# A change to a kernel

A Trainium2 kernel in Tile. Each change is traced through the code before it is run; then its result is given, and at the end why.

## The inputs

From the reference program:

~~~python
D_MODEL = 1024
BATCH = 1
SEQ = 1024
DEPTH = 1
MIX_WIDTH = D_MODEL
HEAD_DIM = 64
N_HEADS = (MIX_WIDTH // 2) // HEAD_DIM
N_KV_HEADS = 2
ATTN_WIDTH = N_HEADS * HEAD_DIM
KV_WIDTH = N_KV_HEADS * HEAD_DIM
CONV_CH = MIX_WIDTH - ATTN_WIDTH
CONV_GROUPS = CONV_CH // HEAD_DIM
CONV_W = 31
IN_WIDTH = ATTN_WIDTH + 2 * KV_WIDTH + 2 * CONV_CH
Q_BLOCK = 128
GRID_W = 64
ROPE_THETA = 10000.0
ROPE_AXIS_DIM = HEAD_DIM // 2
N_KEYS = 128
N_EXPERTS = N_KEYS * N_KEYS
PEER_HEADS = 8
PEER_DQ = 256
PEER_TOPK = 16
TOKEN_CHUNK = 128
EPS = 1e-6
kernel_name = "hybrid_conv_gqa_peer_encoder"
_drawn_inputs = setup_inputs
def setup_inputs(seed: int = 0) -> dict:
    key = jax.random.key(seed)
    ks = jax.random.split(key, 16)
    f32 = jnp.float32
    nrm = lambda k, shp, sc: jax.random.normal(k, shp, f32) * sc
    return {
        "x": nrm(ks[0], (BATCH, SEQ, D_MODEL), 1.0),
        "norm1_g": 1.0 + nrm(ks[1], (D_MODEL,), 0.02),
        "w_in": nrm(ks[2], (D_MODEL, IN_WIDTH), D_MODEL ** -0.5),
        "q_norm_g": 1.0 + nrm(ks[3], (HEAD_DIM,), 0.02),
        "k_norm_g": 1.0 + nrm(ks[4], (HEAD_DIM,), 0.02),
        "conv_dw": nrm(ks[5], (CONV_W, 1, CONV_CH), CONV_W ** -0.5),
        "conv_b": nrm(ks[6], (CONV_CH,), 0.01),
        "conv_ln_g": 1.0 + nrm(ks[7], (CONV_CH,), 0.02),
        "conv_ln_b": nrm(ks[8], (CONV_CH,), 0.01),
        "w_out": nrm(ks[9], (MIX_WIDTH, D_MODEL), MIX_WIDTH ** -0.5),
        "norm2_g": 1.0 + nrm(ks[10], (D_MODEL,), 0.02),
        "peer_wq": nrm(ks[11], (D_MODEL, PEER_HEADS * PEER_DQ), D_MODEL ** -0.5),
        "peer_keys": nrm(ks[12], (2, N_KEYS, PEER_DQ // 2), (PEER_DQ // 2) ** -0.5),
        "peer_u": nrm(ks[13], (N_EXPERTS, D_MODEL), D_MODEL ** -0.5),
        "peer_v": nrm(ks[14], (N_EXPERTS, D_MODEL), 0.3),
        "final_g": 1.0 + nrm(ks[15], (D_MODEL,), 0.02),
    }
def setup_inputs(seed=0):
    import zlib
    import numpy as np
    out = dict(_drawn_inputs(seed))
    spreads = {}
    factors = {'norm1_g': 3.265,
     'q_norm_g': 8.0,
     'k_norm_g': 8.0,
     'conv_b': 14.269,
     'conv_ln_g': 11.79,
     'conv_ln_b': 23.676,
     'norm2_g': 9.994,
     'final_g': 8.215}
    for name, (base, spread) in spreads.items():
        noise = np.random.default_rng([zlib.crc32(name.encode()), seed]).standard_normal(out[name].shape)
        drawn = base * np.exp(spread * noise) if base else spread * noise
        out[name] = __import__('jax').numpy.asarray(drawn.astype(out[name].dtype))
    for name, factor in factors.items():
        out[name] = (out[name] * factor).astype(out[name].dtype)
    return out
~~~

## The kernel

This version passes the check below. Parts that the changes do not touch are left out, as marked.

~~~python
from contextlib import ExitStack
import numpy as np
import concourse.bass as bass
import concourse.tile as tile
from concourse import mybir
import concourse._compat as _compat
def _warn_once_fixed(msg, *args, **kwargs):
    kwargs.pop("level", None)
_compat.warn_once_per_call_stack = _warn_once_fixed
_compat.log.warn_once_per_call_stack = _warn_once_fixed
try:
    import concourse.bass as _b
    _b.log.warn_once_per_call_stack = _warn_once_fixed
except Exception:
    pass
F32 = mybir.dt.float32
F32R = mybir.dt.float32r
BF = mybir.dt.bfloat16
I32 = mybir.dt.int32
U32 = mybir.dt.uint32
AF = mybir.ActivationFunctionType
ALU = mybir.AluOpType
AX = mybir.AxisListType
PSUM = bass.MemoryType.PSUM
RIGHT = "right"
DRAM = bass.MemoryType.DRAM
P = 128
D = 1024
T = 1024
NT = T // P
DC = D // P
NH = 8
HD = 64
CW = 31
PAD = (CW - 1) // 2
NCT = 4
PH = 8
NK = 128
KK = 16
EPS = 1e-6
NEG = -3.4028234663852886e38
NB = [KK // (a + 1) for a in range(KK)]
NCAND = sum(NB)
NG = 3
TB = 32
GCH = 4
NPERS = 4
K0 = 40
WIN = 2
NVI = 5
KW = 3.5
KB = 1.6
MAN = True
NROW = 5
# ... lines 55 to 60 stand in the diff
    V, A, G, PE, SY = nc.vector, nc.scalar, nc.gpsimd, nc.tensor, nc.sync
    def f(ap):
        return ap.bitcast(F32)
    def bc(ap, n, axis):
        s = list(ap.shape)
        return ap.unsqueeze(axis).to_broadcast(s[:axis] + [n] + s[axis:])
    def row(name):
        a = I[name]
        return bass.AP(tensor=a.tensor, offset=a.offset, ap=[[0, P], [1, a.shape[-1]]])
    def chain(*gens):
        for g_ in gens:
            yield from g_
    const = ctx.enter_context(tc.tile_pool(name="const", bufs=1))
    small = ctx.enter_context(tc.tile_pool(name="small", bufs=4))
    dram = ctx.enter_context(tc.tile_pool(name="dram", bufs=1, space=DRAM))
    ident = const.tile([P, P], F32, name="ident")
    SY.dma_start(ident[:], I["ident"])
    ones = const.tile([P, P], F32, name="ones")
    V.memset(ones[:], 1.0)
    mhalf = const.tile([P, 16], F32, name="mhalf")
    V.memset(mhalf[:], -0.5)
    def rpow(dst, src, n, scale):
        m = small.tile([P, 16], F32, name="rp")
        G.tensor_scalar(m[:, :n], src, scale, EPS, op0=ALU.mult, op1=ALU.add)
        G.tensor_tensor(dst, m[:, :n], mhalf[:, :n], op=ALU.pow)
    def rms_scale(src, junk):
        ss = small.tile([P, 1], F32, name="ss")
        A.activation(junk, src, AF.Square, accum_out=ss[:])
        rs = small.tile([P, 1], F32, name="rs")
        rpow(rs[:], ss[:], 1, 1.0 / D)
        return rs
    def split(hi, lo, src, hi_eng=A, lo_eng=V):
        if hi_eng is A:
            A.copy(hi, src)
        else:
            hi_eng.tensor_copy(hi, src)
        lo_eng.tensor_tensor(lo, src, f(hi), op=ALU.subtract)
    def mm3(ps, ah, al, bh, bl, start, stop):
        PE.matmul(ps, ah, bh, start=start, stop=False)
        PE.matmul(ps, ah, bl, start=False, stop=False)
        PE.matmul(ps, al, bh, start=False, stop=stop)
    with ExitStack() as fr:
        qk = fr.enter_context(tc.tile_pool(name="qk", bufs=1))
        Q = qk.tile([P, NT, NH * HD], F32, name="Q")
        KP = qk.tile([P, 2, T], F32R, name="KP")
        VV = qk.tile([P, NT, 2 * HD], F32, name="VV")
        cw = qk.tile([P, NCT, CW], F32, name="cw")
        cvec = qk.tile([P, 3, NCT], F32, name="cvec")
        y = [qk.tile([P, T], F32, name=f"y{c}") for c in range(NCT)]
# ... lines 110 to 215 stand in the diff
                a = I[nm]
                SY.dma_start(gq[:, 2 * j, :], row(nm))
# ... lines 218 to 288 stand in the diff
            SY.dma_start(dbg["VV"], VV[:])
            for c in range(NCT):
# ... lines 291 to 418 stand in the diff
                if h == NH - 1:
                    rz = small.tile([P, NH], F32, name="rz")
                    V.reciprocal(rz[:], sums_[t][:])
                    mo = b_.tile([P, NH, HD], F32, name="mo", tag="mo", bufs=2)
                    V.tensor_tensor(mo[:], po[:].rearrange("p (h d) -> p h d", d=HD), bc(rz[:], HD, 2), op=ALU.mult)
# ... lines 424 to 442 stand in the diff
    if dbg is not None and "x2" in dbg:
        SY.dma_start(dbg["x2"].rearrange("(t p) d -> p t d", p=P), X[:])
    if dbg is not None and dbg.get("stop") == "front":
        for t in range(NT):
            SY.dma_start(out[t * P:(t + 1) * P, :], X[:, t, :])
        ctx.close()
        return
    ND = NT - NG
    TD = ND * P
    SD = dram.tile([NT, P, 2 * PH, NK], F32, name="SD")
    GD = dram.tile([max(TD // TB, 1), P, NK, TB], F32, name="GD")
    HDm = dram.tile([K0, P, TD], F32, name="HDm")
    HND = dram.tile([max(NG, 1), P, D], F32, name="HND")
    gp = ctx.enter_context(tc.tile_pool(name="gp", bufs=1))
    h_ = ExitStack()
    hp_ = h_.enter_context(tc.tile_pool(name="hnp", bufs=1))
    HN = [hp_.tile([P, DC, TD], F32R, name=f"HN{p}") for p in range(2)]
    u_ = ExitStack()
    tk = u_.enter_context(tc.tile_pool(name="tk", bufs=1))
    up = u_.enter_context(tc.tile_pool(name="up", bufs=1))
    psu = u_.enter_context(tc.tile_pool(name="psU", bufs=1, space=PSUM))
    ge, gg = {}, {}
    iota = tk.tile([P, NK], F32, name="iota")
    SY.dma_start(iota[:], I["iota"])
    keys = up.tile([P, 2, NK], F32, name="keys")
    SY.dma_start(keys[:], I["keysT"])
    HG = [up.tile([P, DC, NG * P], F32R, name=f"HG{p}") for p in range(2)] if NG else None
    def hnorm(t, wp, g2):
        h = wp.tile([P, D], F32, name="hn", tag="hn", bufs=2)
        rs = rms_scale(X[:, t, :], h[:])
        V.scalar_tensor_tensor(h[:], X[:, t, :], rs[:], g2[:], op0=ALU.mult, op1=ALU.mult)
        if t < NG:
            A.dma_start(HND[t], h[:])
        if dbg is not None and "hn" in dbg:
            SY.dma_start(dbg["hn"][t * P:(t + 1) * P, :], h[:])
        dst, o = (HG, t * P) if t < NG else (HN, (t - NG) * P)
        for q4 in range(2):
            pt = psu.tile([P, 4, P], F32, name="ptH", tag="g", bufs=2)
            for j in range(4):
                PE.transpose(pt[:, j, :], h[:, (q4 * 4 + j) * P:(q4 * 4 + j + 1) * P], ident[:])
            split(dst[0][:, q4 * 4:q4 * 4 + 4, o:o + P], dst[1][:, q4 * 4:q4 * 4 + 4, o:o + P], pt[:])
    with tc.tile_pool(name="wp", bufs=1) as wp:
        g2 = wp.tile([P, D], F32, name="g2")
        SY.dma_start(g2[:], row("norm2_g"))
        for t in (*range(NG, NT), *range(NG)):
            hnorm(t, wp, g2)
    gb = u_.enter_context(tc.tile_pool(name="gb", bufs=1))
    cuts = [(a, b) for a, b in (((0, 3), (3, ND - 3)) if ND in (5, 6) else [(a, min(4, ND - a)) for a in range(0, ND, 4)])]
    groups = [(HN, a, NG + a, b) for a, b in cuts] + ([(HG, 0, 0, NG)] if NG else [])
    blocks = [(g, blk) for g in groups for blk in range(2 * PH)]
    wst = {}
    def wload(b):
        if b < len(blocks):
            raw = up.tile([P, DC, P], F32, name="wqr", tag="raw", bufs=2)
            SY.dma_start(raw[:], I["peer_wq"][blocks[b][1]])
            wst["raw", b] = raw
    def wsplit(b):
        if b < len(blocks):
            hi = up.tile([P, DC, P], F32R, name="wqh", tag="uh", bufs=2)
            lo = up.tile([P, DC, P], F32R, name="wql", tag="ul", bufs=2)
            split(hi[:], lo[:], wst.pop(("raw", b))[:], lo_eng=G)
            wst["w", b] = (hi, lo)
    def wmat(b):
        (src, o, t0, n), blk = blocks[b]
        N = n * P
        hi, lo = wst.pop(("w", b))
        pq = psu.tile([P, 2, 512], F32, name="pqT", tag="h", bufs=2)
        for dc in range(DC):
# ... lines 511 to 540 left out
    TT, VI, SS = {}, {}, {}
    def sload(t, hd):
        s_ = tk.tile([P, 2, NK], F32, name="s", tag="s", bufs=3)
        SY.dma_start(s_[:], SD[t, :, 2 * hd:2 * hd + 2, :])
        SS[t, hd] = s_
    def topk1(t, hd):
# ... lines 547 to 550 left out
        s_ = SS.pop((t, hd))
        for half in range(2):
            top16(s_[:, half, :], NK, v[:, half, hd, :], ix[:, half, hd, :])
    def topk2(t):
# ... lines 555 to 558 left out
        cs = tk.tile([P, PH, NCAND], F32, name="cs", tag="cs", bufs=1)
        ci = tk.tile([P, PH, NCAND], F32, name="ci", tag="ci", bufs=1)
        for (dst, src) in ((cs, v), (ci, xf)):
# ... lines 562 to 615 left out
        else:
# ... lines 617 to 621 left out
            pt = psu.tile([P, 3, P], F32, name="ptT", tag="s", bufs=2)
# ... lines 623 to 657 left out
    class Gather:
        def __init__(self):
            self.seq = [(ph, t, k) for t in range(NG) for ph in (0, 1) for k in range(P)]
            self.ni = self.nc = 0
            self.rows = {}
            self.hh, self.aa = {}, {}
# ... lines 664 to 670 left out
        def adv(self, n=1):
            for _ in range(n):
                if self.nc >= len(self.seq):
                    return
                while self.ni < len(self.seq) and self.ni < self.nc + NROW:
                    self.issue()
                ph, t, k = self.seq[self.nc]
                r = self.rows.pop(self.nc)
                self.nc += 1
                if ph == 0:
                    if k == 0:
                        self.h = rp.tile([P, D], F32, name="hng", tag="hng", bufs=1)
                        SY.dma_start(self.h[:], HND[t])
                        self.hh[t] = gp.tile([P, P], F32, name=f"hh{t}")
                    jk = rp.tile([P, D], BF, name="gjk", tag="gjk", bufs=1)
                    V.scalar_tensor_tensor(jk[:], r[:], 1.0, self.h[:], op0=ALU.mult, op1=ALU.mult,
                                           accum_out=self.hh[t][:, k:k + 1])
                    if k == P - 1:
                        aa = gp.tile([P, P], F32, name=f"aa{t}")
                        A.activation(aa[:], self.hh[t][:], AF.Gelu_apprx_tanh)
                        V.tensor_tensor(aa[:], aa[:], gg[t][:], op=ALU.mult)
                        self.aa[t] = aa
                else:
                    V.scalar_tensor_tensor(X[:, t, :], r[:], self.aa[t][:, k:k + 1], X[:, t, :], op0=ALU.mult, op1=ALU.add)
# ... lines 695 to 699 left out
    RAW = {}
    def uload(i, pool, bufs):
        raw = pool.tile([P, DC, P], F32, name="ur", tag="raw", bufs=bufs)
        SY.dma_start(raw[:], I["peer_uT"][i])
        RAW["u", i] = raw
    def usplit(i, pool):
        raw = RAW.pop(("u", i))
# ... lines 707 to 712 left out
        for dc in range(d0, d1):
# ... lines 714 to 734 left out
    def kprefetch():
        n1 = sum(1 for k in klist[:ks["i"]] if k[0] == "1")
# ... lines 737 to 788 left out
    with tc.manual_schedule():
# ... lines 790 to 812 left out
        def ustep():
# ... lines 814 to 816 left out
            sg = ust["seg"]
# ... lines 818 to 848 left out
    rp = ctx.enter_context(tc.tile_pool(name="rp", bufs=1, side=RIGHT))
    with ExitStack() as vs:
        vp = vs.enter_context(tc.tile_pool(name="vp", bufs=1))
        psv = vs.enter_context(tc.tile_pool(name="psV", bufs=1, space=PSUM))
# ... lines 853 to 871 left out
        def vload(i):
            raw = vp.tile([P, D], F32, name="vr", tag="raw", bufs=RB)
            SY.dma_start(raw[:], I["peer_v"][i * P:(i + 1) * P, :])
            RAW["v", i] = raw
        def vsplit(i):
            raw = RAW.pop(("v", i))
# ... lines 878 to 907 left out
        def rotate(w, i):
# ... lines 909 to 913 left out
            pr = psv.tile([P, 512], F32, name="prot", tag="r", bufs=2)
# ... lines 915 to 974 left out
def host_arrays(inputs):
# ... lines 976 to 999 left out
    cs = np.cos(ang.astype(np.float64)).astype(np.float32)
    sn = np.sin(ang.astype(np.float64)).astype(np.float32)
    C = np.concatenate([cs, cs], -1).reshape(T, HD)
    S = np.concatenate([-sn, sn], -1).reshape(T, HD)
# ... lines 1004 to 1016 left out
~~~

## The check

Each version is built for the chip and then run in the instruction-level simulator with its race detector on. The run must end, and the outputs must be finite and agree with the reference within bounds. A version can fail by a data race, a semaphore race, a deadlock, NaN or inf, wrong values, a read of memory that it has not written, or a refusal by the build. The simulator fills memory that was never written with NaN and refuses most reads of bytes that still belong to an earlier tile. Tile gives a tile its slot at its first write; tiles of one tag take their slots in the order in which the code first writes them, while other ready work may be reordered; a deadlock over slots is found when the kernel is built.

## Change 1, to the kernel above

~~~diff
--- before.py
+++ after.py
@@ -55,6 +55,10 @@
 PGAT = 0
 RB = 4
 NACT = 0
+RH = 4
+CP1 = 4
+CP2 = 3
+CV2 = 2
 def peer_block(tc, I, out, dbg=None):
     nc = tc.nc
     ctx = ExitStack()
@@ -110,106 +114,193 @@
         cv = fr.enter_context(tc.tile_pool(name="cv", bufs=4))
         cm_ = fr.enter_context(tc.tile_pool(name="cm", bufs=1))
         hp = [None] * NCT
-        def conv_tile(c):
-            if c < 3:
-                V.tensor_scalar(y[c][:], hp[c][:, 0:T], cw[:, c, 0:1], cvec[:, 0, c:c + 1], op0=ALU.mult, op1=ALU.add)
+        def taps_v(c):
+            V.tensor_scalar(y[c][:], hp[c][:, 0:T], cw[:, c, 0:1], cvec[:, 0, c:c + 1], op0=ALU.mult, op1=ALU.add)
+            yield
+            for w in range(1, CW):
+                V.scalar_tensor_tensor(y[c][:], hp[c][:, w:w + T], cw[:, c, w:w + 1], y[c][:],
+                                       op0=ALU.mult, op1=ALU.add)
                 yield
-                for w in range(1, CW):
-                    V.scalar_tensor_tensor(y[c][:], hp[c][:, w:w + T], cw[:, c, w:w + 1], y[c][:],
-                                           op0=ALU.mult, op1=ALU.add)
+        def taps_p(c):
+            A.activation(y[c][:], hp[c][:, 0:T], AF.Identity, bias=cvec[:, 0, c:c + 1], scale=cw[:, c, 0:1])
+            yield
+            for w in range(1, CW):
+                for o in (0, 512):
+                    m = cm_.tile([P, 512], F32, name="cm", tag="cm", bufs=2)
+                    A.activation(m[:], hp[c][:, w + o:w + o + 512], AF.Copy, scale=cw[:, c, w:w + 1])
+                    G.tensor_tensor(y[c][:, o:o + 512], y[c][:, o:o + 512], m[:], op=ALU.add)
                     yield
-            else:
-                A.activation(y[c][:], hp[c][:, 0:T], AF.Identity, bias=cvec[:, 0, c:c + 1], scale=cw[:, c, 0:1])
-                for w in range(1, CW):
-                    for o in (0, 512):
-                        m = cm_.tile([P, 512], F32, name="cm", tag="cm", bufs=2)
-                        A.activation(m[:], hp[c][:, w + o:w + o + 512], AF.Copy, scale=cw[:, c, w:w + 1])
-                        G.tensor_tensor(y[c][:, o:o + 512], y[c][:, o:o + 512], m[:], op=ALU.add)
-                    yield
-        sides = []
-        class Side:
-            def __init__(self, gen):
-                self.gen, self.done = gen, False
+        class Steps:
+            def __init__(self):
+                self.q = []
+            def add(self, gen):
+                self.q.append(gen)
             def adv(self, n):
-                for _ in range(n):
-                    if not self.done and next(self.gen, "end") == "end":
-                        self.done = True
+                while n > 0 and self.q:
+                    if next(self.q[0], "end") == "end":
+                        self.q.pop(0)
+                    else:
+                        n -= 1
+        ct_v, ct_p = Steps(), Steps()
         with ExitStack() as st:
             a_ = st.enter_context(tc.tile_pool(name="A", bufs=1))
             ps = st.enter_context(tc.tile_pool(name="psA", bufs=2, space=PSUM))
-            g1 = a_.tile([P, D], F32, name="g1")
+            st.enter_context(tc.manual_schedule())
+            g1 = a_.tile([P, D], F32, name="g1", tag="wqkv", bufs=8)
             gq = a_.tile([P, 4, HD], F32, name="gq")
-            HT = [[a_.tile([P, 2, 512], F32R, name=f"HT{p}_{i}", tag="hT", bufs=16) for i in range(8)] for p in range(2)]
+            HT = [[a_.tile([P, 4, 512], F32R, name=f"HT{p}_{i}") for i in range(4)] for p in range(2)]
+            raws = {}
             def hT(p, dc, t0, n):
                 th, o = divmod(t0, 512)
-                return HT[p][th * 4 + dc // 2][:, dc % 2, o:o + n]
-            def prep(t):
-                h = a_.tile([P, D], F32, name="h", tag="h", bufs=2)
-                SY.dma_start(h[:], I["x"][t * P:(t + 1) * P, :])
-                if t == 0:
-                    SY.dma_start(g1[:], row("norm1_g"))
-                jk = a_.tile([P, D], BF, name="jk", tag="jk", bufs=1)
+                return HT[p][th * 2 + dc // 4][:, dc % 4, o:o + n]
+            def load(key):
+                r = a_.tile([P, D], F32, name="h", tag="h", bufs=RH)
+                if key[0] == "x":
+                    SY.dma_start(r[:], I["x"][key[1] * P:(key[1] + 1) * P, :])
+                elif key[0] == "ag":
+                    SY.dma_start(r[:].rearrange("p (c n) -> p c n", c=DC), I["w_ag"][key[1]])
+                else:
+                    SY.dma_start(r[:, :768], I["w_qkv"][:, key[1], :])
+                raws[key] = r
+            order = [("x", 0), ("x", 1), ("ag", 7), ("x", 2), ("ag", 3), ("x", 3), ("x", 4), ("x", 5), ("x", 6), ("x", 7)]
+            order += [("ag", b) for c in (0, 1, 2) for b in (NCT + c, c)]
+            order += [("q", j) for j in range(DC)]
+            ol = dict(i=0)
+            def more(n=1):
+                for _ in range(n):
+                    if ol["i"] < len(order):
+                        load(order[ol["i"]])
+                        ol["i"] += 1
+            def prep_a(t):
+                h = raws[("x", t)]
+                jk = a_.tile([P, D], BF, name="jk", tag="jk", bufs=2)
                 rs = rms_scale(h[:], jk[:])
                 V.scalar_tensor_tensor(h[:], h[:], rs[:], g1[:], op0=ALU.mult, op1=ALU.mult)
+            def prep_b(t):
+                h = raws.pop(("x", t))
+                th, o = divmod(t * P, 512)
                 for q4 in range(2):
-                    pt = ps.tile([P, 4, P], F32, name="ptA", tag="t")
+                    pt = ps.tile([P, 4, P], F32, name="ptA", tag="t", bufs=4)
                     for j in range(4):
                         dc = q4 * 4 + j
                         PE.transpose(pt[:, j, :], h[:, dc * P:(dc + 1) * P], ident[:])
-                    for j in range(2):
-                        dc = q4 * 4 + 2 * j
-                        th, o = divmod(t * P, 512)
-                        split(HT[0][th * 4 + dc // 2][:, :, o:o + P], HT[1][th * 4 + dc // 2][:, :, o:o + P],
-                              pt[:, 2 * j:2 * j + 2, :])
-            PQ = {}
-            def qkv(t):
-                pq = ps.tile([P, 768], F32, name="pq", tag="big")
+                    split(HT[0][th * 2 + q4][:, :, o:o + P], HT[1][th * 2 + q4][:, :, o:o + P], pt[:])
+                more()
+            WAG, WQ, PA = {}, {}, {}
+            def wsplit_ag(b, lo_eng=V):
+                raw = raws.pop(("ag", b))
+                hl = [a_.tile([P, DC, P], F32R, name="wag", tag="wqkv", bufs=8) for _ in range(2)]
+                split(hl[0][:], hl[1][:], raw[:].rearrange("p (c n) -> p c n", c=DC), lo_eng=lo_eng)
+                WAG[b] = hl
+                more()
+            def wsplit_q(j, lo_eng):
+                if j % 2 == 0:
+                    WQ[j // 2] = [a_.tile([P, 2, 768], F32R, name=f"wq{p}{j}", tag="wqkv", bufs=8) for p in range(2)]
+                hl = WQ[j // 2]
+                raw = raws.pop(("q", j))
+                split(hl[0][:, j % 2, :], hl[1][:, j % 2, :], raw[:, :768], lo_eng=lo_eng)
+                more()
+            def ag_mm(c, th, k):
+                if k == 1:
+                    PA[c, th] = ps.tile([P, 2, 512], F32, name="pa", tag="big", bufs=2)
+                w = WAG[k * NCT + c]
                 for dc in range(DC):
-                    for st3 in range(3):
-                        for (n0, n1) in ((0, 512), (512, 768)):
-                            PE.matmul(pq[:, n0:n1], hT((0, 0, 1)[st3], dc, t * P, P),
-                                      WQ[(0, 1, 0)[st3]][dc // 2][:, dc % 2, n0:n1],
-                                      start=dc == 0 and st3 == 0, stop=dc == DC - 1 and st3 == 2)
-                PQ[t] = pq
-            KR = {}
-            def rope_(t):
-                pq = PQ.pop(t)
-                rope = a_.tile([P, 4, HD], F32, name="rope", tag="rope", bufs=2)
-                SY.dma_start(rope[:, 0:2, :], I["rope"][t])
+                    mm3(PA[c, th][:, k, :], w[0][:, dc, :], w[1][:, dc, :],
+                        hT(0, dc, th * 512, 512), hT(1, dc, th * 512, 512), dc == 0, dc == DC - 1)
+            def ag_sg(c, th):
+                sg = a_.tile([P, 512], F32, name="sg", tag="jk", bufs=2)
+                A.activation(sg[:], PA[c, th][:, 1, :], AF.Sigmoid)
+                PA[c, th] = (PA[c, th], sg)
+            def ag_mul(c, th):
+                pa, sg = PA.pop((c, th))
+                if th == 0:
+                    hp[c] = cv.tile([P, T + 2 * PAD], F32, name=f"hp{c}", tag="hp")
+                    V.memset(hp[c][:, :PAD], 0.0)
+                    V.memset(hp[c][:, PAD + T:], 0.0)
+                V.tensor_tensor(hp[c][:, PAD + th * 512:PAD + (th + 1) * 512], pa[:, 0, :], sg[:], op=ALU.mult)
+            PK, PQ, NQ, KR = {}, {}, {}, {}
+            def kv_mm(t, dcs=range(DC)):
+                if dcs[0] == 0:
+                    PK[t] = ps.tile([P, 512], F32, name="pkv", tag="t", bufs=4)
+                for dc in dcs:
+                    for s3 in range(3):
+                        PE.matmul(PK[t][:, :256], hT((0, 0, 1)[s3], dc, t * P, P), WQ[dc // 2][(0, 1, 0)[s3]][:, dc % 2, 512:768],
+                                  start=dc == 0 and s3 == 0, stop=dc == DC - 1 and s3 == 2)
+            def q_mm(t, dcs=range(DC)):
+                if dcs[0] == 0:
+                    PQ[t] = ps.tile([P, 2, 512], F32, name="pq", tag="big", bufs=2)
+                for dc in dcs:
+                    for s3 in range(3):
+                        PE.matmul(PQ[t][:, 0, :], hT((0, 0, 1)[s3], dc, t * P, P), WQ[dc // 2][(0, 1, 0)[s3]][:, dc % 2, 0:512],
+                                  start=dc == 0 and s3 == 0, stop=dc == DC - 1 and s3 == 2)
+            RP = {}
+            def rope_ld(t):
+                r = a_.tile([P, 4, HD], F32, name="rope", tag="rope", bufs=2)
+                SY.dma_start(r[:, 0:2, :], I["rope"][t])
+                RP[t] = r
+            def rope_w(t):
+                r = RP[t]
                 for cs in range(2):
-                    G.tensor_tensor(rope[:, 2 + cs, :], rope[:, cs, :], gq[:, 2 + cs, :], op=ALU.mult)
-                    G.tensor_tensor(rope[:, cs, :], rope[:, cs, :], gq[:, cs, :], op=ALU.mult)
-                sq = a_.tile([P, 640], F32, name="sq", tag="nq", bufs=2)
-                A.activation(sq[:], pq[:, :640], AF.Square)
+                    G.tensor_tensor(r[:, 2 + cs, :], r[:, cs, :], gq[:, 2 + cs, :], op=ALU.mult)
+                for cs in range(2):
+                    G.tensor_tensor(r[:, cs, :], r[:, cs, :], gq[:, cs, :], op=ALU.mult)
+            def norm1(t, src, nh, tag):
+                sq = a_.tile([P, nh * HD], F32, name="sq", tag=tag, bufs=RH if tag == "h" else 3)
+                A.activation(sq[:], src, AF.Square)
                 ss = small.tile([P, 10], F32, name="ss10")
-                V.tensor_reduce(ss[:], sq[:].rearrange("p (h d) -> p h d", d=HD), axis=AX.X, op=ALU.add)
+                V.tensor_reduce(ss[:, :nh], sq[:].rearrange("p (h d) -> p h d", d=HD), axis=AX.X, op=ALU.add)
                 rs10 = small.tile([P, 10], F32, name="rs10")
-                rpow(rs10[:], ss[:], 10, 1.0 / HD)
-                n = a_.tile([P, 10, HD], F32, name="nq", tag="nq", bufs=2)
-                V.tensor_tensor(n[:], pq[:, :640].rearrange("p (h d) -> p h d", d=HD), bc(rs10[:], HD, 2), op=ALU.mult)
-                A.copy(VV[:, t, :], pq[:, 640:768])
-                t2 = a_.tile([P, 10, HD], F32, name="t2", tag="nq", bufs=2)
+                rpow(rs10[:, :nh], ss[:, :nh], nh, 1.0 / HD)
+                NQ[t, nh] = rs10
+            def norm2(t, src, nh, tag, cs, dst):
+                rs10 = NQ.pop((t, nh))
+                rope = RP[t]
+                n = a_.tile([P, nh, HD], F32, name="h", tag=tag, bufs=RH if tag == "h" else 3)
+                V.tensor_tensor(n[:], src.rearrange("p (h d) -> p h d", d=HD), bc(rs10[:, :nh], HD, 2), op=ALU.mult)
+                t2 = a_.tile([P, nh, HD], F32, name="t2", tag=tag, bufs=RH if tag == "h" else 3)
+                for half in range(2):
+                    o = t2[:].rearrange("p h (a b c) -> p h a b c", a=2, b=2)[:, :, :, half, :]
+                    i0 = n[:].rearrange("p h (a b c) -> p h a b c", a=2, b=2)[:, :, :, 1 - half, :]
+                    i1 = rope[:, cs + 1, :].rearrange("p (a b c) -> p a b c", a=2, b=2)[:, :, half, :]
+                    V.tensor_tensor(o, i0, bc(i1, nh, 1), op=ALU.mult)
+                G.tensor_tensor(n[:], n[:], bc(rope[:, cs, :], nh, 1), op=ALU.mult)
+                G.tensor_tensor(dst, n[:], t2[:], op=ALU.add)
+            def k1(t):
+                norm1(t, PK[t][:, 0:128], 2, "nk")
+                A.copy(VV[:, t, :], PK[t][:, 128:256])
+            def k2(t):
                 kr = a_.tile([P, 2, HD], F32, name="kr", tag="kr", bufs=2)
-                for (h0, nh, cs, dst) in ((8, 2, 2, kr[:]), (0, 8, 0, Q[:, t, :].rearrange("p (h d) -> p h d", d=HD))):
-                    nn = n[:, h0:h0 + nh, :]
-                    for half in range(2):
-                        o = t2[:, h0:h0 + nh, :].rearrange("p h (a b c) -> p h a b c", a=2, b=2)[:, :, :, half, :]
-                        i0 = nn.rearrange("p h (a b c) -> p h a b c", a=2, b=2)[:, :, :, 1 - half, :]
-                        i1 = rope[:, cs + 1, :].rearrange("p (a b c) -> p a b c", a=2, b=2)[:, :, half, :]
-                        V.tensor_tensor(o, i0, bc(i1, nh, 1), op=ALU.mult)
-                    G.tensor_tensor(dst, nn, bc(rope[:, cs, :], nh, 1), op=ALU.mult)
-                    G.tensor_tensor(dst, dst, t2[:, h0:h0 + nh, :], op=ALU.add)
+                norm2(t, PK.pop(t)[:, 0:128], 2, "nk", 2, kr[:])
                 KR[t] = kr
-            def ktrans(t):
+            def k3(t):
                 kr = KR.pop(t)
-                pk = ps.tile([P, 4, P], F32, name="pk", tag="t")
                 kd = a_.tile([P, 2, 2, HD], F32, name="kd", tag="kd", bufs=1)
                 V.tensor_copy(kd[:], bc(kr[:], 2, 2))
+                pk = ps.tile([P, 4, P], F32, name="pk", tag="t", bufs=4)
                 for kv in range(2):
                     PE.transpose(pk[:, kv, :], kd[:, kv].rearrange("p a b -> p (a b)"), ident[:])
                 dst = KP[:, :, t * P:(t + 1) * P]
                 A.copy(dst, pk[:, 0:2, :])
                 V.tensor_tensor(dst[HD:], pk[HD:, 0:2, :], f(dst[HD:]), op=ALU.subtract)
+            def q1(t):
+                norm1(t, PQ[t][:, 0, :], 8, "h")
+            def q2(t):
+                norm2(t, PQ.pop(t)[:, 0, :], 8, "h", 0, Q[:, t, :].rearrange("p (h d) -> p h d", d=HD))
+                RP.pop(t)
+            more(2)
+            SY.dma_start(g1[:], row("norm1_g"))
+            more(RH - 2)
+            prep_a(0)
+            prep_a(1)
+            prep_b(0)
+            wsplit_ag(7, G)
+            prep_a(2)
+            prep_b(1)
+            wsplit_ag(3, G)
+            prep_a(3)
+            prep_b(2)
+            prep_a(4)
+            prep_b(3)
             SY.dma_start(cw[:], I["conv_w"])
             SY.dma_start(cvec[:], I["conv_vec"])
             for j, nm in enumerate(["q_norm_g", "k_norm_g"]):
@@ -218,71 +309,102 @@
                 for b4 in range(4):
                     SY.dma_start(gq[:, 2 * j + 1, b4 * 16:b4 * 16 + 16],
                                  bass.AP(tensor=a.tensor, offset=a.offset + (b4 ^ 1) * 16, ap=[[0, P], [1, 16]]))
+            ag_mm(3, 0, 1)
+            prep_a(5)
+            prep_b(4)
+            ag_mm(3, 0, 0)
+            ag_sg(3, 0)
+            prep_a(6)
+            prep_b(5)
+            prep_a(7)
+            prep_b(6)
+            prep_b(7)
+            ag_mul(3, 0)
             V.tensor_scalar(gq[:, 0:2, :], gq[:, 0:2, :], HD ** -0.5, None, op0=ALU.mult)
-            WAG = {}
-            def load_ag(c):
-                w = []
-                for blk in (c, NCT + c):
-                    hl = [a_.tile([P, DC, P], F32R, name="wag", tag="wqkv", bufs=8) for _ in range(2)]
-                    for d0 in range(0, DC, 4):
-                        raw = a_.tile([P, 4, P], F32, name="wr2", tag="wraw", bufs=1)
-                        SY.dma_start(raw[:], I["w_ag"][blk, :, d0:d0 + 4, :])
-                        split(hl[0][:, d0:d0 + 4, :], hl[1][:, d0:d0 + 4, :], raw[:])
-                    w.append(hl)
-                WAG[c] = w
-            def aggate(c):
-                w = WAG.pop(c)
-                hpc = cv.tile([P, T + 2 * PAD], F32, name=f"hp{c}", tag="hp")
-                V.memset(hpc[:, :PAD], 0.0)
-                V.memset(hpc[:, PAD + T:], 0.0)
-                hp[c] = hpc
+            ag_mm(3, 1, 1)
+            wsplit_ag(4, G)
+            ag_mm(3, 1, 0)
+            ag_sg(3, 1)
+            wsplit_ag(0, G)
+            ag_mul(3, 1)
+            WAG.pop(3), WAG.pop(7)
+            ct_v.add(taps_v(3))
+            seq = [0, 1, 2]
+            for ci_, c in enumerate(seq):
+                nb_ = [4 + seq[ci_ + 1], seq[ci_ + 1]] if ci_ < 2 else []
                 for th in range(2):
-                    pa = ps.tile([P, 2, 512], F32, name="pa", tag="big")
-                    for k in range(2):
-                        for dc in range(DC):
-                            mm3(pa[:, k, :], w[k][0][:, dc, :], w[k][1][:, dc, :],
-                                hT(0, dc, th * 512, 512), hT(1, dc, th * 512, 512), dc == 0, dc == DC - 1)
-                    sg = a_.tile([P, 512], F32, name="sg", tag="jk", bufs=1)
-                    A.activation(sg[:], pa[:, 1, :], AF.Sigmoid)
-                    V.tensor_tensor(hpc[:, PAD + th * 512:PAD + (th + 1) * 512], pa[:, 0, :], sg[:], op=ALU.mult)
-            prep(0)
-            load_ag(3)
-            for t in range(1, NT):
-                prep(t)
-            load_ag(0)
-            aggate(3)
-            load_ag(1)
-            side3 = Side(conv_tile(3))
-            side3.adv(8)
-            aggate(0)
-            load_ag(2)
-            sides.append(Side(conv_tile(0)))
-            sides[0].adv(16)
-            side3.adv(8)
-            aggate(1)
-            sides.append(Side(conv_tile(1)))
-            sides[0].adv(16)
-            sides.pop(0)
-            side3.adv(8)
-            aggate(2)
-            sides.append(Side(conv_tile(2)))
-            sides[0].adv(20)
-            side3.adv(100)
-            WQ = [[a_.tile([P, 2, 768], F32R, name=f"wq{p}{j}", tag="wqkv", bufs=8) for j in range(4)] for p in range(2)]
-            for j in range(DC):
-                raw = a_.tile([P, 768], F32, name="wraw", tag="wraw", bufs=1)
-                SY.dma_start(raw[:], I["w_qkv"][:, j, :])
-                split(WQ[0][j // 2][:, j % 2, :], WQ[1][j // 2][:, j % 2, :], raw[:], lo_eng=V if j % 2 == 0 else G)
-            for t in range(NT + 2):
-                if t < NT:
-                    qkv(t)
-                if 0 <= t - 2 < NT:
-                    ktrans(t - 2)
-                if t < NT:
-                    rope_(t)
-                    sides[0].adv(4)
-                    if sides[0].done:
-                        sides.pop(0)
+                    for k in (1, 0):
+                        ag_mm(c, th, k)
+                        if th == 1 and k == 1 and nb_:
+                            wsplit_ag(nb_[0])
+                        if th == 0 and k == 1 and ci_ == 2:
+                            wsplit_q(0, V)
+                            wsplit_q(1, G)
+                        if th == 1 and k == 1 and ci_ == 2:
+                            wsplit_q(2, V)
+                            wsplit_q(3, G)
+                        if th == 1 and k == 0 and nb_:
+                            wsplit_ag(nb_[1])
+                        if k == 0:
+                            ag_sg(c, th)
+                            ct_v.adv(1)
+                            ag_mul(c, th)
+                            ct_v.adv(2)
+                        else:
+                            ct_v.adv(3)
+                        ct_p.adv(CP1)
+                WAG.pop(c), WAG.pop(c + 4)
+                (ct_p if ci_ == 0 else ct_v).add((taps_p if ci_ == 0 else taps_v)(c))
+            lo4, hi4 = range(0, 4), range(4, 8)
+            rope_ld(0)
+            rope_ld(1)
+            for t in (0, 1):
+                kv_mm(t, lo4)
+                q_mm(t, lo4)
+            for j in range(4, 8):
+                wsplit_q(j, V if j % 2 == 0 else G)
+            for t in (0, 1):
+                kv_mm(t, hi4)
+                q_mm(t, hi4)
+            def tile_ew(t):
+                rope_w(t)
+                k1(t)
+                q1(t)
+                k2(t)
+                ct_v.adv(CV2)
+                q2(t)
+                ct_p.adv(CP2)
+                if t + 2 < NT:
+                    rope_ld(t + 2)
+            tile_ew(0)
+            for t in range(2, NT):
+                if t < 6:
+                    kv_mm(t)
+                    k3(t - 2)
+                    q_mm(t)
+                    tile_ew(t - 1)
+                elif t == 6:
+                    kv_mm(6)
+                    k3(4)
+                    tile_ew(5)
+                    kv_mm(7)
+                    k3(5)
+                    q_mm(6)
+                    rope_w(6)
+                    k1(6)
+                    k2(6)
+                    rope_w(7)
+                    k1(7)
+                    k2(7)
+                    k3(6)
+                else:
+                    q1(6)
+                    q_mm(7)
+                    k3(7)
+                    q2(6)
+                    ct_v.adv(2)
+                    q1(7)
+                    q2(7)
         if dbg is not None and "Q" in dbg:
             SY.dma_start(dbg["Q"], Q[:])
             SY.dma_start(dbg["KP"], f(KP[:]))
@@ -291,128 +413,168 @@
                 SY.dma_start(dbg["hp"][c], hp[c][:])
         xp = ctx.enter_context(tc.tile_pool(name="xp", bufs=1, side=RIGHT))
         X = xp.tile([P, NT, D], F32, name="X")
-        for t in range(NT):
-            SY.dma_start(X[:, t, :], I["x"][t * P:(t + 1) * P, :])
         with ExitStack() as st:
             b_ = st.enter_context(tc.tile_pool(name="B", bufs=1))
             ps = st.enter_context(tc.tile_pool(name="psB", bufs=1, space=PSUM))
-            def layernorm_units():
+            st.enter_context(tc.manual_schedule())
+            def side_bank(name):
+                return ps.tile([P, 512], F32, name=name, tag="x", bufs=1)
+            def layernorm_steps():
                 avg = b_.tile([P, P], F32, name="avg")
                 V.memset(avg[:], 1.0 / 512)
                 vv = small.tile([P, NT], F32, name="vv")
                 for th in range(2):
                     s_ = slice(th * 512, th * 512 + 512)
-                    pm = ps.tile([P, 512], F32, name="pm", tag="pt", bufs=3)
+                    yield "p"
+                    pm = side_bank("pm")
                     for c in range(NCT):
                         PE.matmul(pm[:], avg[:], y[c][:, s_], start=c == 0, stop=c == NCT - 1)
-                    for c in range(NCT):
-                        V.tensor_tensor(y[c][:, s_], y[c][:, s_], pm[:], op=ALU.subtract)
-                    yield
                     sqs = []
                     for c in range(NCT):
+                        yield "c" if c % 2 == 0 else "q"
+                        V.tensor_tensor(y[c][:, s_], y[c][:, s_], pm[:], op=ALU.subtract)
                         q_ = b_.tile([P, 512], F32, name="csq", tag="csq", bufs=4)
                         A.activation(q_[:], y[c][:, s_], AF.Square)
                         sqs.append(q_)
-                    pv = ps.tile([P, 512], F32, name="pv", tag="pt", bufs=3)
+                    yield "p"
+                    pv = side_bank("pv")
                     for t4 in range(4):
                         for c in range(NCT):
                             PE.matmul(pv[:, 2 * t4:2 * t4 + 2], sqs[c][:, t4 * P:(t4 + 1) * P], ones[:, 0:2],
                                       start=c == 0, stop=c == NCT - 1)
+                    yield "c"
                     V.tensor_copy(vv[:, th * 4:th * 4 + 4], pv[:, 0:8].rearrange("p (a b) -> p a b", b=2)[:, :, 0])
-                    yield
                 rv = small.tile([P, NT], F32, name="rv")
                 rpow(rv[:], vv[:], NT, 1.0 / 512)
                 for th in range(2):
                     s_ = slice(th * 512, th * 512 + 512)
-                    pr = ps.tile([P, 512], F32, name="pr", tag="pt", bufs=3)
+                    yield "c"
+                    dgs = []
                     for t4 in range(4):
-                        dg = b_.tile([P, P], F32, name="dg", tag="dg", bufs=2)
+                        dg = b_.tile([P, P], F32, name="dg", tag="dg", bufs=4)
                         V.tensor_scalar(dg[:], ident[:], rv[:, th * 4 + t4:th * 4 + t4 + 1], None, op0=ALU.mult)
-                        PE.matmul(pr[:, t4 * P:(t4 + 1) * P], ones[:], dg[:], start=True, stop=True)
+                        dgs.append(dg)
+                    yield "p"
+                    pr = side_bank("pr")
+                    for t4 in range(4):
+                        PE.matmul(pr[:, t4 * P:(t4 + 1) * P], ones[:], dgs[t4][:], start=True, stop=True)
                     for c in range(NCT):
+                        yield "c" if c % 2 == 0 else "q"
                         V.tensor_tensor(y[c][:, s_], y[c][:, s_], pr[:], op=ALU.mult)
+                for th in range(2):
+                    s_ = slice(th * 512, th * 512 + 512)
+                    yield "c"
+                    for c in range(NCT):
                         A.activation(y[c][:, s_], y[c][:, s_], AF.Silu, bias=cvec[:, 2, c:c + 1], scale=cvec[:, 1, c:c + 1])
-                    yield
             WO = {}
-            def load_wo(c, pool, tag, bufs):
+            def wo_load(c):
                 raw = b_.tile([P, D], F32, name="woraw", tag="woraw", bufs=2)
                 SY.dma_start(raw[:], I["w_out"][c])
+                WO[c] = raw
+            def wo_split(c, pool, tag, bufs, lo_eng=G):
                 hl = [pool.tile([P, D], F32R, name=f"wo{c}{p}", tag=tag, bufs=bufs) for p in range(2)]
-                split(hl[0][:], hl[1][:], raw[:], lo_eng=G)
+                split(hl[0][:], hl[1][:], WO[c][:], lo_eng=lo_eng)
                 WO[c] = hl
             def outproj(t, src):
                 mT = [b_.tile([P, 4, P], F32R, name=f"mT{p}", tag=f"mT{p}", bufs=2) for p in range(2)]
                 if src is None:
                     c0 = 4
                     for c in range(NCT):
+                        if c % 2 == 0:
+                            yield "q"
                         split(mT[0][:, c, :], mT[1][:, c, :], y[c][:, t * P:(t + 1) * P])
                 else:
                     c0 = 0
-                    pt = ps.tile([P, 4, P], F32, name="pmT", tag="pt", bufs=3)
+                    yield "p"
+                    pt = ps.tile([P, 4, P], F32, name="pmT", tag="x", bufs=1)
                     for j in range(4):
                         PE.transpose(pt[:, j, :], src[:, j * P:(j + 1) * P], ident[:])
+                    yield "c"
                     split(mT[0][:], mT[1][:], pt[:])
                 for n0 in (0, 512):
-                    po = ps.tile([P, 512], F32, name="pwo", tag="pt", bufs=3)
+                    yield "p"
+                    po = side_bank("pwo")
                     for c in range(4):
                         mm3(po[:], mT[0][:, c, :], mT[1][:, c, :], WO[c0 + c][0][:, n0:n0 + 512], WO[c0 + c][1][:, n0:n0 + 512],
                             c == 0, c == 3)
+                    yield "c"
                     V.tensor_tensor(X[:, t, n0:n0 + 512], X[:, t, n0:n0 + 512], po[:], op=ALU.add)
-                    yield
-            def conv_side():
-                for s_ in sides:
-                    yield from s_.gen
-                yield from layernorm_units()
-                for c in (6, 7):
-                    load_wo(c, cv, "hp", 4)
-                    yield
-                for t in range(NT):
-                    yield from outproj(t, None)
-            for c in (0, 1, 2, 3, 4, 5):
-                load_wo(c, b_, "wo", 12)
-            cside = Side(conv_side())
+            def wo_conv():
+                yield "q"
+                wo_load(6)
+                wo_load(7)
+                yield "q"
+                wo_split(6, cv, "hp", 4)
+                yield "q"
+                wo_split(7, cv, "hp", 4)
             units = [(t, h) for t in range(NT) for h in range(NH)]
-            qT, Pm_, sums_, po_ = {}, {}, {}, {}
+            NU = len(units)
+            QD, qT, Pm_, PT_, sums_, po_, S_ = {}, {}, {}, {}, {}, {}, {}
             pend = []
-            def stage1(t, h):
+            convq = []
+            side = dict(gen=None, need=None, started=False)
+            def slot(s):
+                if side["gen"] is None:
+                    if not pend and not convq:
+                        return
+                    side["gen"] = (pend or convq).pop(0)
+                    side["need"] = next(side["gen"])
+                if side["need"] == s:
+                    side["need"] = next(side["gen"], None)
+                    if side["need"] is None:
+                        side["gen"] = None
+            def qd_copy(g):
+                t, h = units[4 * g]
+                qd = b_.tile([P, 4, 2, HD], F32, name="qd", tag="qd", bufs=2)
+                A.copy(qd[:], bc(Q[:, t, h * HD:(h + 4) * HD].rearrange("p (h d) -> p h d", d=HD), 2, 2))
+                QD[g] = qd
+            def qt_make(g):
+                qd = QD.pop(g)
+                pt = ps.tile([P, 4, P], F32, name="ptq", tag="pt", bufs=2)
+                for j in range(4):
+                    PE.transpose(pt[:, j, :], qd[:, j].rearrange("p a b -> p (a b)"), ident[:])
+                qh = b_.tile([P, 4, P], F32R, name="qh", tag="qh", bufs=2)
+                ql = b_.tile([P, 4, P], F32R, name="ql", tag="ql", bufs=2)
+                split(qh[:], ql[:], pt[:])
+                qT[g] = (qh, ql)
+            def s_mm(u):
+                t, h = units[u]
                 kv = h // (NH // 2)
-                if h % 4 == 0:
-                    ptq = ps.tile([P, 4, P], F32, name="ptq", tag="pt", bufs=3)
-                    qh = b_.tile([P, 4, P], F32R, name="qh", tag="qh", bufs=2)
-                    ql = b_.tile([P, 4, P], F32R, name="ql", tag="ql", bufs=2)
-                    qd = b_.tile([P, 4, 2, HD], F32, name="qd", tag="qd", bufs=2)
-                    A.copy(qd[:], bc(Q[:, t, h * HD:(h + 4) * HD].rearrange("p (h d) -> p h d", d=HD), 2, 2))
-                    for j in range(4):
-                        PE.transpose(ptq[:, j, :], qd[:, j].rearrange("p a b -> p (a b)"), ident[:])
-                    split(qh[:], ql[:], ptq[:])
-                    qT[t, kv] = (qh, ql)
-                if h == 0:
-                    sums_[t] = small.tile([P, NH], F32, name="sums")
-                qh, ql = qT[t, kv]
+                qh, ql = qT[u // 4]
                 S = ps.tile([P, T], F32, name="S", tag="S", bufs=2)
                 for n0 in (0, 512):
                     PE.matmul(S[:, n0:n0 + 512], qh[:, h % 4, :], KP[:, kv, n0:n0 + 512], start=True, stop=False)
                     PE.matmul(S[:, n0:n0 + 512], ql[:, h % 4, :], KP[:, kv, n0:n0 + 512], start=False, stop=True)
+                S_[u] = S
+            def s_exp(u):
+                t, h = units[u]
+                S = S_.pop(u)
+                if h == 0:
+                    sums_[t] = small.tile([P, NH], F32, name="sums")
                 mx = small.tile([P, 1], F32, name="mx")
                 V.tensor_reduce(mx[:], S[:], axis=AX.X, op=ALU.max, negate=True)
                 Pm = b_.tile([P, T], F32, name="Pm", tag="Pm", bufs=2)
                 A.activation(Pm[:], S[:], AF.Exp, bias=mx[:], accum_out=sums_[t][:, h:h + 1])
-                Pm_[t, h] = Pm
-            def stage2(t, h):
-                kv = h // (NH // 2)
-                Pm = Pm_.pop((t, h))
-                if h == 0:
-                    po_[t] = ps.tile([P, NH * HD], F32, name="po", tag="po", bufs=1)
-                po = po_[t]
+                Pm_[u] = Pm
+            def p_tr(u):
+                Pm = Pm_.pop(u)
                 PT = b_.tile([P, NT, P], F32, name="PT", tag="PT", bufs=2)
                 for q4 in range(2):
-                    pt = ps.tile([P, 4, P], F32, name="ptP", tag="pt", bufs=3)
+                    pt = ps.tile([P, 4, P], F32, name="ptP", tag="pt", bufs=2)
                     for j in range(4):
                         PE.transpose(pt[:, j, :], Pm[:, (q4 * 4 + j) * P:(q4 * 4 + j + 1) * P], ident[:])
                     if q4 == 0:
                         A.copy(PT[:, 0:4, :], pt[:])
                     else:
                         V.tensor_copy(PT[:, 4:8, :], pt[:])
+                PT_[u] = PT
+            def pv(u):
+                t, h = units[u]
+                kv = h // (NH // 2)
+                PT = PT_.pop(u)
+                if h == 0:
+                    po_[t] = ps.tile([P, NH * HD], F32, name="po", tag="po", bufs=1)
+                po = po_[t]
                 for kt in range(NT):
                     PE.matmul(po[:, h * HD:(h + 1) * HD], PT[:, kt, :], VV[:, kt, kv * HD:(kv + 1) * HD],
                               start=kt == 0, stop=kt == NT - 1)
@@ -424,19 +586,46 @@
                     if dbg is not None and "att" in dbg:
                         SY.dma_start(dbg["att"][t], mo[:].rearrange("p a b -> p (a b)"))
                     pend.append(outproj(t, mo[:].rearrange("p a b -> p (a b)")))
-            stage1(*units[0])
-            for i in range(len(units)):
-                if i + 1 < len(units):
-                    stage1(*units[i + 1])
-                stage2(*units[i])
-                if pend and units[i][1] in (1, 3):
-                    if next(pend[0], "end") == "end":
-                        pend.pop(0)
-                cside.adv(1)
-            cside.adv(1000)
-            for g_ in pend:
-                for _ in g_:
-                    pass
+            wo_load(0)
+            wo_load(1)
+            for t in range(NT):
+                SY.dma_start(X[:, t, :], I["x"][t * P:(t + 1) * P, :])
+            qd_copy(0)
+            qt_make(0)
+            s_mm(0)
+            s_mm(1)
+            s_exp(0)
+            s_exp(1)
+            for u in range(NU + 1):
+                slot("c")
+                if u < NU:
+                    p_tr(u)
+                g = (u + 4) // 4
+                if u % 4 == 0 and 4 * g < NU:
+                    qd_copy(g)
+                if u + 2 < NU:
+                    s_mm(u + 2)
+                if u % 4 == 1 and 4 * g < NU and (u + 3) // 4 == g:
+                    qt_make(g)
+                slot("p")
+                if u > 0:
+                    pv(u - 1)
+                if u + 2 < NU:
+                    s_exp(u + 2)
+                if u < 6:
+                    wo_split(u, b_, "wo", 12)
+                    if u + 2 < 6:
+                        wo_load(u + 2)
+                ct_v.adv(1)
+                if u % 2 == 0:
+                    ct_p.adv(1)
+                if not ct_v.q and not ct_p.q and not side["started"]:
+                    side["started"] = True
+                    convq += [layernorm_steps(), wo_conv()] + [outproj(t, None) for t in range(NT)]
+                slot("q")
+            while side["gen"] is not None or pend or convq:
+                for s in "cpq":
+                    slot(s)
             if dbg is not None and "y" in dbg:
                 for c in range(NCT):
                     SY.dma_start(dbg["y"][c], y[c][:])
~~~

### Trace

**Step 1. The hunks.**
- Constants `RH`, `CP1`, `CP2`, `CV2`.
- Conv taps: `taps_v`, `taps_p` and a `Steps` queue. They touch `hp`, `y` and tag `cm`. Channel tile 3 moves to V, tile 0 to A/G.
- Stage A: `manual_schedule`; `g1` joins tag `wqkv` (8 slots); `HT` becomes [P,4,512]; raw loads share tag `h` (4 slots); PSUM tags `t` (4) and `big` (2); tags `jk` (2), `nk` (3), `rope`, `kr`, `kd`.
- The call sequence of stage A.
- Stage B: `manual_schedule`; PSUM tags `x` (1), `pt` (2), `S` (2), `po` (1); `slot`, `pend`, `convq`; `dg` gets 4 slots.
- The unit loop over 64 units, then a drain.

**Step 2. Space.** PSUM A: `t` 4 × 1 bank plus `big` 2 × 2 is 8. PSUM B: `x` 1, `pt` 2, `S` 2 × 2, `po` 1 is 8. The Trainium skill (PSUM) gives 8 banks, so both fit exactly. SBUF A falls slightly: `h` grows by 8 KiB and `jk` by 2, while separate `g1` (4), `wraw` (3) and `nq` (5, now `nk` 1.5) go. B gains 1 KiB for `dg`.

**Step 3. Does the load order match the pops on tag `h`?** `more(2)` and `more(RH - 2)` load x0, x1, ag7, x2. `prep_b(0)` pops x0 and loads ag3; `wsplit_ag(7, G)` loads x3; `prep_b(1)` x4; `wsplit_ag(3, G)` x5; `prep_b(2)` x6; `prep_b(3)` x7; `prep_b(4..7)` load ag4, ag0, ag5, ag1. Then splits 4, 0, 5, 1, 6, 2 load ag6, ag2, q0, q1, q2, q3, and `wsplit_q(0..3)` load q4 to q7. Every pop finds its key, and each load follows the last read of a freed slot. At most four are live. `sq`, `n` and `t2` enter the tag only after `wsplit_q(7)`.

**Step 4. `wqkv`, 8 slots.** `g1`, wag7 ×2, wag3 ×2, wag4 ×2, wag0 hi make eight. wag0 lo needs a ninth: `g1` is last read in `prep_a(7)`, earlier in the code. wag5 follows `ag_mm(0, 1, 1)`, after wag7's last read `ag_mm(3, 1, 1)`; wag1 takes wag3's. wag6 and wag2 take wag4's and wag0's, read in the c = 0 trip. `WQ[0]` takes wag5's, `WQ[1]` wag1's, both finished with c = 1. `WQ[2]` and `WQ[3]` are written after the c = 2 trip. The first `kv_mm(t, lo4)` reads only `WQ[0]` and `WQ[1]`, already split. Closed.

**Step 5. `jk`, 2 slots.** `ag_sg(3, 0)` fills `sg`, then `prep_a(6)` and `prep_a(7)` each write a `jk`, and only then does `ag_mul(3, 0)` read `sg`. Would jk7 be forced onto `sg`'s slot? Strict rotation would hang: V's product in `prep_a(7)` precedes `ag_mul` and needs jk7's accumulation. But slots come from a free pool, and jk6 has no reader, so its slot is free once its Square ends. jk7 takes that one. This is the narrowest place of stage A.

**Step 6. Indices and values.** `hT` uses `th * 2 + dc // 4` and `dc % 4`; `prep_b` writes `th * 2 + q4` with j = `dc % 4`: equal. `ag_mm(3, 0, 1)` comes after `prep_b(3)`, which completes columns 0..511; `ag_mm(3, 1, 1)` after `prep_b(7)`. `WQ[j // 2][p]` is read as `WQ[dc // 2][(0, 1, 0)[s3]]`: equal. `k == 1` creates `PA`, and k = 1 always comes first. `rope_w` forms rows 2, 3 before overwriting 0, 1. `ss[:, :nh]` and `rs10[:, :nh]` are written over exactly the part read. G reads only SBUF: V reads the PSUM `src` in `norm2`, and the splits with `lo_eng=G` have SBUF raw input, so the ban on G touching PSUM is kept.

**Step 7. PSUM groups and slots in A.** With `lo4`/`hi4` four groups are open at once: two `pkv` in one-bank tiles and two `pq`, each in its own bank. The skill's PSUM page warns of a second start in the same bank; none shares one. `q_mm(2)` needs PQ0, read in `tile_ew(0)`. `q_mm(5)` needs PQ3, read by `tile_ew(3)` in the t = 4 trip. `q_mm(6)` needs PQ4, read in the t = 5 trip; `q_mm(7)` needs PQ5, read by `tile_ew(5)`. `kr`: kr6 and kr7 are written after `k3(5)`. `rope_ld(t + 2)` follows `q2(t)`. Closed.

**Step 8. Do the taps finish before layer norm?** `taps_v` yields 31 times, three times over: 93. Stage A advances 12 per c (36), 2 × 6 in `tile_ew` and 2 at t = 7: 50. 43 remain. `taps_p` yields 61; A advances 16 + 16 + 18 = 50; 11 remain, at even u. `ct_p` is emptied at u = 22, `ct_v` at u = 43 by the extra `adv` that meets the end. Only then does `started` admit `layernorm_steps()`. `hp` slots are reused by `wo_split(6, cv, ...)` still later.

**Step 9. Can a delayed `outproj` leave `mo` without a slot?** `mo(t)` is written at u = 8t + 8, 2 slots. mo(4) comes at u = 40; its generator runs p41, c42, p42, c43, p43, c44. Layer norm then starts at p44: th 0 ends at c48, th 1 at c52, scaling runs c53 to q58, Silu at c59 and c60. At p60 `pend` yields outproj(5), which transposes mo(5). mo(7) is written at u = 64, so mo(5) is read first in code. The margin is four trips, and the hang is avoided. Earlier `mo`s drain within four trips.

**Step 10. The unit loop.** `s_mm(u + 2)` takes S(u)'s slot, read by `s_exp(u)` earlier. `s_exp(u + 2)` writes Pm over Pm(u), read in `p_tr(u)`. PT(u) replaces PT(u − 2), read by `pv(u - 2)` in trip u − 1. `qt_make(1)` is at u = 1, `s_mm(4)` at u = 2; the last is `qt_make(15)` at u = 57, `s_mm(60)` at 58. At u = 64 only `pv(63)` runs. `po` is read into `mo` before the next `h == 0`.

**Step 11. Tag `x`, one slot.** One generator is active at a time, and each reads its bank before its next `side_bank`: `pm` through four subtractions before `pv`, `pmT` split before `pwo`. `WO[0..5]` are split by u = 5, before the first `pend` at u = 8; `WO[6]`, `WO[7]` come from `wo_conv()`, ahead of the conv `outproj`s. The drain cycles "cpq" until all are empty.

**Step 12. Weighing.** No fault was met. The riskiest new accesses are the `jk` slot under a live `sg`, closed by the free pool, and the `mo(7)` slot, closed by outproj(5) popping at p60 before u = 64. The remaining risk is a hang over slots if the builder rotates slots strictly. The forecast is a pass.

Verdict before the run: it passes the check (chance of passing: 83 in 100).

### Result

The version passed the check.

## Why change 1 passed

A near version deadlocked:

~~~text
DeadlockException: Deadlock detected!
Tile rope_1214 (needed by I-1215, InstDMACopy from kernel.py::239) is waiting for a slot of tag 'rope' (without tag= or offset=, a tile's tag is its name) of pool 'A' (bufs=2); all of that tag's slots are held by rope_1108, rope_947.
Tile pk_1137 (needed by I-1138, InstMatmult from kernel.py::281) is waiting for a slot of tag 't' of pool 'psA' (bufs=2); all of that tag's slots are held by pkv_1110, pkv_975.
If the tiles on a line above must be live at the same time, raise bufs= for their tag or give some of them another tag.
  line 1213, in kernel: with tile.TileContext(nc) as tc:
~~~

From that version to this one:

~~~diff
--- before.py
+++ after.py
@@ -181,5 +181,5 @@
                 th, o = divmod(t * P, 512)
                 for q4 in range(2):
-                    pt = ps.tile([P, 4, P], F32, name="ptA", tag="t")
+                    pt = ps.tile([P, 4, P], F32, name="ptA", tag="t", bufs=4)
                     for j in range(4):
                         dc = q4 * 4 + j
@@ -203,5 +203,5 @@
             def ag_mm(c, th, k):
                 if k == 1:
-                    PA[c, th] = ps.tile([P, 2, 512], F32, name="pa", tag="big", bufs=3)
+                    PA[c, th] = ps.tile([P, 2, 512], F32, name="pa", tag="big", bufs=2)
                 w = WAG[k * NCT + c]
                 for dc in range(DC):
@@ -222,5 +222,5 @@
             def kv_mm(t, dcs=range(DC)):
                 if dcs[0] == 0:
-                    PK[t] = ps.tile([P, 512], F32, name="pkv", tag="t")
+                    PK[t] = ps.tile([P, 512], F32, name="pkv", tag="t", bufs=4)
                 for dc in dcs:
                     for s3 in range(3):
@@ -229,5 +229,5 @@
             def q_mm(t, dcs=range(DC)):
                 if dcs[0] == 0:
-                    PQ[t] = ps.tile([P, 2, 512], F32, name="pq", tag="big", bufs=3)
+                    PQ[t] = ps.tile([P, 2, 512], F32, name="pq", tag="big", bufs=2)
                 for dc in dcs:
                     for s3 in range(3):
@@ -277,5 +277,5 @@
                 kd = a_.tile([P, 2, 2, HD], F32, name="kd", tag="kd", bufs=1)
                 V.tensor_copy(kd[:], bc(kr[:], 2, 2))
-                pk = ps.tile([P, 4, P], F32, name="pk", tag="t")
+                pk = ps.tile([P, 4, P], F32, name="pk", tag="t", bufs=4)
                 for kv in range(2):
                     PE.transpose(pk[:, kv, :], kd[:, kv].rearrange("p a b -> p (a b)"), ident[:])
@@ -500,6 +500,5 @@
                     yield "c"
                     V.tensor_tensor(X[:, t, n0:n0 + 512], X[:, t, n0:n0 + 512], po[:], op=ALU.add)
-            def conv_steps():
-                yield from layernorm_steps()
+            def wo_conv():
                 yield "q"
                 wo_load(6)
@@ -509,30 +508,19 @@
                 yield "q"
                 wo_split(7, cv, "hp", 4)
-                for t in range(NT):
-                    yield from outproj(t, None)
             units = [(t, h) for t in range(NT) for h in range(NH)]
             NU = len(units)
             QD, qT, Pm_, PT_, sums_, po_, S_ = {}, {}, {}, {}, {}, {}, {}
             pend = []
-            side = dict(gen=None, need=None, conv=None, started=False)
+            convq = []
+            side = dict(gen=None, need=None, started=False)
             def slot(s):
                 if side["gen"] is None:
-                    if pend:
-                        side["gen"] = pend.pop(0)
-                    elif side["conv"] is not None:
-                        side["gen"] = side["conv"]
-                        if side["need"] is None and side["started"]:
-                            side["need"] = side["cneed"]
-                    else:
+                    if not pend and not convq:
                         return
-                    if side["need"] is None:
-                        side["need"] = next(side["gen"])
-                        if side["gen"] is side["conv"]:
-                            side["started"] = True
+                    side["gen"] = (pend or convq).pop(0)
+                    side["need"] = next(side["gen"])
                 if side["need"] == s:
                     side["need"] = next(side["gen"], None)
                     if side["need"] is None:
-                        if side["gen"] is side["conv"]:
-                            side["conv"] = None
                         side["gen"] = None
             def qd_copy(g):
@@ -632,8 +620,9 @@
                 if u % 2 == 0:
                     ct_p.adv(1)
-                if not ct_v.q and not ct_p.q and not side["started"] and side["conv"] is None:
-                    side["conv"] = conv_steps()
+                if not ct_v.q and not ct_p.q and not side["started"]:
+                    side["started"] = True
+                    convq += [layernorm_steps(), wo_conv()] + [outproj(t, None) for t in range(NT)]
                 slot("q")
-            while side["gen"] is not None or pend or side["conv"] is not None:
+            while side["gen"] is not None or pend or convq:
                 for s in "cpq":
                     slot(s)
~~~

The easiest place to break is PSUM tag `t` in the software-pipelined QKV loop. At t = 2, `kv_mm(2)` writes pkv(2) while pkv(1) is still unread: `tile_ew(1)`, whose `k1` and `k2` read it, comes after `k3(0)`. `k3(0)` needs a third tile, `pk`. Three are live at once, also in the t = 6 trip (pkv(6), pkv(7), `pk`). `bufs=4` covers that peak.

The near version left `bufs` off, so `t` had the pool's two. Its message says so: `pk_1137` waits while `pkv_1110` and `pkv_975` hold both slots, likely pkv(2) and pkv(1). `A.copy(dst, pk[:, 0:2, :])` stands before `tile_ew(1)`'s reads of pkv(1) on the same engine, and `manual_schedule` appears to keep that order, so nothing frees a slot. The `rope_1214` line is likely downstream: rope(3) waits for rope(1), last read in `tile_ew(1)`.

The banks come from `big`, cut from three to two: 3 × 2 + 2 = 8 becomes 2 × 2 + 4 = 8. Two suffice, because `q_mm(t)` follows `tile_ew(t - 2)`.

The other edit splits `conv_steps` into `convq`. Kept whole, it would likely hold `side["gen"]` past u = 64 and leave mo(7) without a slot; not run. The two-slot rule is the message's; the peak comes from the code.

On a chip. No chip run of this version is shown, and a pass in the simulator leaves that open.

The trace in hindsight. The forecast was right. The deciding count is missing, though: step 2 shows that four `t` banks fit, and step 7 checks `pq`, `kr` and `rope`, but neither counts pkv(t − 1), pkv(t) and `pk` live together, which is where the near version hung. Step 9 recounts correctly: layer norm runs p44 to c60, outproj(5) starts at p60, mo(7) comes at u = 64; that closes the second risk. Step 5 rested on the free-pool rule for `jk`; the pass settles that no slot deadlock arises there. Step 12 named `jk` and `mo` as riskiest rather than `t`.

To carry over. When a loop is software-pipelined under a fixed schedule, count for each PSUM tag the tiles written but not yet read at every allocation, including helper tiles that share the tag, and compare with `bufs`; fitting eight banks does not show that.
